# A change to a kernel

A Trainium2 kernel in Tile for eight cores. Each change is traced through the code before it is run; then its result is given, and at the end why.

## The inputs

From the reference program:

~~~python
D_MODEL = 1024
BATCH = 1
SEQ = 1024
DEPTH = 1
N_HEADS_A = 16
N_KV_A = 2
HEAD_DIM_A = 64
GROUP_A = N_HEADS_A // N_KV_A
CMP_BLOCK = 32
CMP_STRIDE = 16
CMP_HIDDEN = 128
SEL_BLOCK = 64
SEL_TOPK = 16
WINDOW = 512
Q_BLOCK = 128
N_HEADS_R = 4
KEY_DIM_R = 128
VAL_DIM_R = 256
RET_CHUNK = 128
D_FF = ((8 * D_MODEL + 767) // 768) * 256
ROPE_THETA = 10000.0
EPS = 1e-6
NEG = -1e30
BIG = 1e9
W_Q_A = N_HEADS_A * HEAD_DIM_A
W_KV_A = 3 * 2 * N_KV_A * HEAD_DIM_A
W_G_A = 3 * N_HEADS_A
W_Q_R = N_HEADS_R * KEY_DIM_R
W_K_R = N_HEADS_R * KEY_DIM_R
W_V_R = N_HEADS_R * VAL_DIM_R
W_G_R = N_HEADS_R * VAL_DIM_R
W_MERGE = 2 * D_MODEL
IN_WIDTHS = (W_Q_A, W_KV_A, W_G_A, W_Q_R, W_K_R, W_V_R, W_G_R, W_MERGE)
IN_SPLITS = tuple(int(v) for v in np.cumsum(IN_WIDTHS)[:-1])
N_IN = sum(IN_WIDTHS)
kernel_name = "nsa_retention_gated_hybrid_block"
_drawn_inputs = setup_float32
def setup_float32(seed: int = 0) -> dict:
    key = jax.random.key(0)
    ks = jax.random.split(key, 20)
    f32 = jnp.float32
    L = DEPTH
    nrm = lambda k, shape, s: jax.random.normal(k, shape, f32) * s
    gain = lambda k: 1.0 + 0.1 * jax.random.normal(k, (L, D_MODEL), f32)
    cmp_in = CMP_BLOCK * HEAD_DIM_A
    return {
        "x": jax.random.normal(ks[0], (BATCH, SEQ, D_MODEL), f32),
        "g_pre_mix": gain(ks[1]),
        "w_in": nrm(ks[2], (L, D_MODEL, N_IN), D_MODEL ** -0.5),
        "cmp_pos_k": nrm(ks[3], (L, CMP_BLOCK, HEAD_DIM_A), 0.1),
        "cmp_w1_k": nrm(ks[4], (L, cmp_in, CMP_HIDDEN), cmp_in ** -0.5),
        "cmp_w2_k": nrm(ks[5], (L, CMP_HIDDEN, HEAD_DIM_A), CMP_HIDDEN ** -0.5),
        "cmp_pos_v": nrm(ks[6], (L, CMP_BLOCK, HEAD_DIM_A), 0.1),
        "cmp_w1_v": nrm(ks[7], (L, cmp_in, CMP_HIDDEN), cmp_in ** -0.5),
        "cmp_w2_v": nrm(ks[8], (L, CMP_HIDDEN, HEAD_DIM_A), CMP_HIDDEN ** -0.5),
        "w_branch_a": nrm(ks[9], (L, N_HEADS_A * HEAD_DIM_A, D_MODEL), (N_HEADS_A * HEAD_DIM_A) ** -0.5),
        "w_branch_b": nrm(ks[10], (L, N_HEADS_R * VAL_DIM_R, D_MODEL), (N_HEADS_R * VAL_DIM_R) ** -0.5),
        "w_out": nrm(ks[11], (L, D_MODEL, D_MODEL), D_MODEL ** -0.5),
        "g_post_mix": gain(ks[12]),
        "g_pre_ffn": gain(ks[13]),
        "w_ffn_gate": nrm(ks[14], (L, D_MODEL, D_FF), D_MODEL ** -0.5),
        "w_ffn_up": nrm(ks[15], (L, D_MODEL, D_FF), D_MODEL ** -0.5),
        "w_ffn_down": nrm(ks[16], (L, D_FF, D_MODEL), D_FF ** -0.5),
        "g_post_ffn": gain(ks[17]),
    }
def setup_float32(seed=0):
    import zlib
    import numpy as np
    out = dict(_drawn_inputs(seed))
    spreads = {}
    factors = {'cmp_pos_k': 8.0}
    for name, (base, spread) in spreads.items():
        noise = np.random.default_rng([zlib.crc32(name.encode()), seed]).standard_normal(out[name].shape)
        drawn = base * np.exp(spread * noise) if base else spread * noise
        out[name] = __import__('jax').numpy.asarray(drawn.astype(out[name].dtype))
    for name, factor in factors.items():
        out[name] = (out[name] * factor).astype(out[name].dtype)
    return out
def setup_inputs():
    return {k: jnp.asarray(v).astype(jnp.bfloat16) for k, v in setup_float32(0).items()}
~~~

## The kernel

This version passes the check below. Parts that the changes do not touch are left out, as marked.

~~~python
from contextlib import ExitStack
import numpy as np
import ml_dtypes
import concourse.bass as bass
import concourse.tile as tile
from concourse.kernels.custom_comms.operand import DstId, remote_transfer
from concourse.libnrt import PhysicalAddress, get_dma_mask_from_physical, logical_to_physical_core_id
from concourse import mybir
BF = mybir.dt.bfloat16
F32 = mybir.dt.float32
ACT = mybir.ActivationFunctionType
ALU = mybir.AluOpType
AX = mybir.AxisListType
GROUPS = [list(range(8))]
NPBF = ml_dtypes.bfloat16
S = 1024
D = 1024
P = 128
KT = 8
NT = 8
# ... lines 21 to 34 left out
def _tables():
    pos = np.arange(S, dtype=np.float64)
# ... lines 37 to 67 left out
    t = np.arange(S)
    valid = (n[None, :] * 16 + 31 <= t[:, None]) & (n[None, :] < 63)
    mc = np.where(valid, 0.0, NEG)
    mcq = mc.reshape(NT, P, 64).transpose(1, 0, 2)
    mcq = np.concatenate([mcq, np.broadcast_to(m_edge_q[:, None], (P, NT, P))], 2).reshape(P, NT * 192)
    mck = np.full((P, NT, P), NEG)
    mck[:64] = mc.T.reshape(64, NT, P)
    mck = mck.reshape(P, NT * P)
# ... lines 76 to 89 left out
def kernel(tc, ins, outs):
# ... lines 91 to 97 left out
    w_in = ins["w_in"][0].rearrange("(k p) c -> p k c", p=P)
    pid = nc.sync.partition_id()
    grp = nc.sync.snap(pid // 4)
    tg = nc.sync.snap(pid % 4)
    half = nc.sync.snap(pid % 2)
    with ExitStack() as es:
        ENG = mybir.EngineType
        es.enter_context(tc.manual_schedule(engines={ENG.PE, ENG.DVE, ENG.Activation, ENG.Pool}))
# ... lines 106 to 115 stand in the diff
        at = aes.enter_context(tc.sbuf_pool(name="at", bufs=1))
        tmp = aes.enter_context(tc.sbuf_pool(name="atmp", bufs=2))
        fr = fes.enter_context(tc.sbuf_pool(name="fr", bufs=1))
        ftm = fes.enter_context(tc.sbuf_pool(name="ftm", bufs=2))
        tc.swap_default_side()
        nhalf = con.tile([P, 1], F32, name="nhalf")
        nc.gpsimd.memset(nhalf[:], -0.5)
        x2 = []
        for t in range(2):
            xt = fr.tile([P, D], BF, name="x2_%d" % t)
            nc.sync.dma_start(out=xt[:], in_=x[bass.ds(tg * 256 + t * P, P), :])
            x2.append(xt)
# ... lines 128 to 153 left out
        def load(out, in_):
# ... lines 155 to 157 left out
            stream.append(d)
        def wload(pool, src):
            t = pool.tile([P, 8, 1024], BF, name="wch")
            for k in range(src.shape[1]):
                load(t[:, k, 0:src.shape[2]], src[:, k, :])
# ... lines 163 to 172 left out
        load_qk(256, O_KR + grp * 256)
        mcm = at.tile([P, NT * 192 + NT * P], BF, name="mcm")
        load(mcm[:], d_mc[:, :])
        mcq = mcm[:, 0:NT * 192]
        mck = mcm[:, NT * 192:]
        for k in (0, 2, 4, 6):
            load(c1[:, k:k + 2, 512:1024], w_in[:, k:k + 2, bass.ds(O_VR + grp * 512, 512)])
        xown = con.tile([P, D], BF, name="xown")
# ... lines 181 to 191 stand in the diff
        warm_up(7)
        ks_a = at.tile([67, S], BF, name="ks_a")
        kw_a = at.tile([67, S], BF, name="kw_a")
        kcm_a = at.tile([67, P], BF, name="kcm_a")
        kcmh = at.tile([P, 64], BF, name="kcmh")
        vc_n = at.tile([P, 65], BF, name="vc_n")
        kvs = fr.tile([P, 772], BF, name="kvs")
        for b, t in ((0, kcm_a), (1, ks_a), (2, kw_a)):
# ... lines 200 to 205 left out
        nc.gpsimd.memset(vc_n[:], 0.0)
        nc.gpsimd.memset(vc_n[0:64, 64:65], 1.0)
        h2 = fr.tile([P, KT, 256], BF, name="h2")
# ... lines 209 to 211 left out
        kvr = at.tile([P, 4, 772], BF, name="kvr")
        qT = at.tile([P, S], BF, name="qT")
# ... lines 214 to 216 left out
        cc = ces.enter_context(tc.collective(replica_groups=GROUPS, shared_outs=[kvr[:], qT[:], rrv[:], vrv[:]], sems=4))
        passed = cc.remote_sem_update_broadcast(cc.sems[3]).ins
        def to_group(n, pieces, outs_):
            for arm in tc.SwitchCoreId([ENG.Pool]):
# ... lines 221 to 223 left out
                for m in range(4):
# ... lines 225 to 229 left out
                    for q, (dst, src) in enumerate(ps):
                        mask = sum(1 << e for e in range(4 * m + q * w, 4 * m + (q + 1) * w))
                        assert mask & free == mask
                        sends.append(remote_transfer(dst_ids=[DstId(rid=pa.rid, pnc=pa.pnc)], dma_engine_mask=mask, remote_sem=cc.sems[n].sem, src=src, dst=dst))
                cc.remote_dma_fused(sends)
            cc.wait_inc(cc.sems[n], 16, acquire=outs_)
        def rms_r(src, junk):
            ss = sm.tile([P, 1], F32, name="ss")
            nc.scalar.activation(out=junk, in_=src, func=ACT.Square, accum_out=ss[:])
            r = sm.tile([P, 1], F32, name="r")
            nc.vector.tensor_scalar(out=r[:], in0=ss[:], scalar1=1.0 / D, scalar2=EPS, op0=ALU.mult, op1=ALU.add)
            r2 = sm.tile([P, 1], F32, name="r2")
# ... lines 242 to 248 stand in the diff
        rr = [rms_r(x2[t][:], h2[:, 4 * t:4 * t + 4, :].rearrange("p a b -> p (a b)")) for t in range(2)]
        for t in range(2):
            nc.vector.tensor_scalar_mul(out=x2[t][:], in0=x2[t][:], scalar1=rr[t][:])
        for t in range(2):
            norm_t(x2[t], h2[:, :, t * P:(t + 1) * P], gpre[:, 0:8])
            if t == 0:
                warm_up(2)
        def pair(w, col, scale):
            pz = ps2.tile([P, 2, 256], F32, name="pz", tag="sp")
            for u in range(2):
                for k in range(KT):
                    nc.tensor.matmul(pz[:, u, :], w[:, k, col + u * P:col + (u + 1) * P], h2[:, k, :], start=(k == 0), stop=(k == KT - 1))
            zb = ftm.tile([P, 2, 256], BF, name="zb")
# ... lines 262 to 268 stand in the diff
            t2 = ftm.tile([P, 2, 256], BF, name="t2")
            nc.vector.tensor_mul(t2[:], pr[:], cs[:, 2 * tbl + 1, :].unsqueeze(1).to_broadcast([P, 2, 256]))
            return t1, t2
        def q_out(j, zb):
            t1, t2 = rope(zb, 0, r64)
            nc.vector.tensor_add(qsnd[:, 2 * j:2 * j + 2, :], t1[:], t2[:])
# ... lines 275 to 296 stand in the diff
        nc.vector.tensor_add(kvs[:, 256:512], t1[:, 1, :], t2[:, 1, :])
        to_group(0, lambda m, s_: [(kvr[:, s_, :], kvs[:])], [kvr[:]])
        zq0 = pair(c0, 256, 0.125)
        zq1 = pair(c0, 512, 0.125)
        q_out(0, zq0)
# ... lines 302 to 312 stand in the diff
                nc.tensor.matmul(pbz[a][:], cw1[lo:lo + 64, l, :], posT[lo:lo + 64, l:l + 1], start=(l == 0), stop=(l == 31))
        hb = at.tile([P, 2], F32, name="hb")
        for a in range(2):
            nc.vector.tensor_copy(hb[:, a:a + 1], pbz[a][:])
        def v4(t):
            return t.rearrange("p (a b) -> p a b", a=4)
        kcT = at.tile([P, 64, 16], BF, name="kcT")
        ksh = at.tile([P, S], BF, name="ksh")
        kwh = at.tile([P, S], BF, name="kwh")
        qa = at.tile([67, 2, S], BF, name="qa")
# ... lines 323 to 329 stand in the diff
                src = kcT[lo:lo + 64, 0:63, l] if l < 16 else kcT[lo:lo + 64, 1:64, l - 16]
                nc.tensor.matmul(ph[a][:], cw1[lo:lo + 64, l, :], src, start=(l == 0), stop=(l == 31))
        zr1 = pair(c1, 256, 1.0)
        hx = at.tile([P, 2, 63], F32, name="hx")
        for a in range(2):
            nc.vector.tensor_scalar_add(out=hx[:, a, :], in0=ph[a][:], scalar1=hb[:, a:a + 1])
        hq = at.tile([P, 2, 63], F32, name="hq")
        nc.vector.tensor_mul(hq[:], hx[:], hx[:])
        nc.vector.tensor_scalar(out=hq[:], in0=hq[:], scalar1=0.044715, scalar2=1.0, op0=ALU.mult, op1=ALU.add)
        nc.vector.tensor_mul(hq[:], hq[:], hx[:])
        hth = at.tile([P, 2, 63], F32, name="hth")
        nc.scalar.activation(out=hth[:], in_=hq[:], func=ACT.Tanh, scale=float(np.sqrt(2.0 / np.pi)))
# ... lines 342 to 350 stand in the diff
        nc.vector.tensor_scalar_mul(out=kcmh[64:128, 0:63], in0=pk[:], scalar1=0.5)
        nc.vector.tensor_scalar_mul(out=vc_n[0:63, 0:64], in0=pk2[:], scalar1=0.5)
        for h in range(2):
            nc.vector.tensor_copy(qa[0:64, h, :], qT[64 * h:64 * h + 64, :])
        hTo = con.tile([P, KT, P], BF, name="hTo")
        rsend = con.tile([P, NT, P], BF, name="rsend")
        ysend = con.tile([P, NT, P], BF, name="ysend")
# ... lines 358 to 364 stand in the diff
        own = []
        def own_stats():
            own.append(rms_r(xown[:], x2[0][:]))
# ... lines 368 to 374 stand in the diff
            return ins[name][0].rearrange("(k p) c -> p k c", p=P)
        ret_t = {}
# ... lines 377 to 384 stand in the diff
            inn = tmp.tile([P, P], BF, name="inn")
            nc.vector.tensor_mul(inn[:], pi, rt[:, 0:P])
            qs = kn = None
            if i > 0:
                qs = tmp.tile([P, P], BF, name="qs")
                nc.gpsimd.tensor_tensor(out=qs[:], in0=qr_i, in1=rt[:, P:2 * P], op=ALU.mult)
# ... lines 391 to 407 stand in the diff
                    nc.vector.scalar_tensor_tensor(out=R[:], in0=R[:], scalar=rt[:, 2 * P + 1:2 * P + 2], in1=pu, op0=ALU.mult, op1=ALU.add)
                nc.scalar.copy(out=Rb[:], in_=R[:])
        nms = []
        for b in range(2):
            nm = at.tile([P, 2, 67], BF, name="nm%d" % b)
            nc.gpsimd.memset(nm[:], 0.0)
            nms.append(nm)
        def j_first(i):
            return max(0, i - 4)
        def max_pass(i):
            qsl = slice(i * P, (i + 1) * P)
            W = (i + 1) * P
            j0 = j_first(i)
            nm = nms[i % 2]
            pmx = tmp.tile([P, 2, 4], F32, name="pmx")
            segs = []
            for u, c in enumerate(range(0, W, 512)):
                n = min(512, W - c)
                o = nm[:, :, 65:66] if W <= 512 else pmx[:, :, u:u + 1]
                segs.append([(ks_a, ksh, c, n, mdq if c + n == W else None, n - P, o)])
            cmp_seg = (kcm_a, kcmh, 0, 64, mcq[:, i * 192:i * 192 + (192 if i > j0 + 3 else 64)], 0, nm[:, :, 64:65])
            if i - j0 == 4:
                segs.append([(kw_a, kwh, (j0 + 1) * P, 512, mdq, 384, pmx[:, :, 2:3])])
                segs.append([cmp_seg, (kw_a, kwh, j0 * P, P, True, 0, pmx[:, :, 3:4])])
            else:
                segs.append([(kw_a, kwh, 0, W, mdq, W - P, nm[:, :, 66:67])])
                segs.append([cmp_seg])
            def step(seg):
                ps = ps2.tile([P, 2, 512], F32, name="smx", tag="sp")
                b = 0
                for ka, kh, c, n, mk, mo, o in seg:
                    if mk is not None and mk is not True:
                        mw = mk.shape[1]
                        for h in range(2):
                            nc.tensor.matmul(ps[:, h, b + mo:b + mo + mw], ident, mk, start=True, stop=False, skip_group_check=True)
                    nc.tensor.matmul(ps[:, 0, b:b + n], qT[0:64, qsl], ka[0:64, c:c + n], start=(mk is None), stop=True, skip_group_check=True)
                    nc.tensor.matmul(ps[:, 1, b:b + n], qT[64:128, qsl], kh[64:128, c:c + n], start=(mk is None), stop=True, skip_group_check=True)
                    b += n
                b = 0
# ... lines 447 to 471 stand in the diff
                for u, (ka, j, mk) in enumerate(gr_):
                    nc.tensor.matmul(st[:, u], ka[:, j * P:(j + 1) * P], qa[:, :, qsl], start=True, stop=(mk != 3))
                    if mk == 3:
                        nc.tensor.matmul(st[:, u], ident, mck[:, qsl].unsqueeze(1).to_broadcast([P, 2, P]), start=False, stop=True)
                nc.scalar.activation(out=pt_all[:, g0:g0 + len(gr_)], in_=st[:, 0:len(gr_)], func=ACT.Exp)
                for u, (ka, j, mk) in enumerate(gr_):
                    v = pt_all[:, g0 + u]
                    if mk == 1:
                        nc.gpsimd.affine_select(out=v, in_=v, compare_op=ALU.is_ge, fill=0.0, base=0, pattern=[[0, 2], [1, P]], channel_multiplier=-1)
                    elif mk == 2:
# ... lines 482 to 497 stand in the diff
            po = pos.pop(i)
            sm6 = sm.tile([P, 3, 2], F32, name="sm6")
            nc.vector.tensor_scalar_max(out=sm6[:], in0=po[:, :, :, 64], scalar1=1e-30)
            rc6 = sm.tile([P, 3, 2], F32, name="rc6")
            nc.vector.reciprocal(rc6[:], sm6[:])
            sc6 = sm.tile([P, 3, 2], F32, name="sc6")
            nc.vector.tensor_mul(sc6[:], rc6[:], vrv[:, i // 2, (i % 2) * 134 + 128:(i % 2) * 134 + 134].rearrange("p (h b) -> p b h", b=3))
            yv = tmp.tile([P, 6, 64], BF, name="yv")
            nc.vector.tensor_tensor(out=yv[:], in0=po[:].rearrange("p b h d -> p (b h) d")[:, :, 0:64],
                                    in1=sc6[:].rearrange("p b h -> p (b h)").unsqueeze(2).to_broadcast([P, 6, 64]), op=ALU.mult)
            yvs[i] = yv
# ... lines 509 to 515 stand in the diff
        thm = con.tile([P, 16, P], BF, name="thm")
        sg = con.tile([P, D], BF, name="sg")
        def merge_gate(j):
# ... lines 519 to 525 stand in the diff
                    nc.tensor.matmul(pz[:, u, :], wm[f // 8][:, k, (f % 8) * P:(f % 8 + 1) * P], hTo[:, k, :], start=(k == 0), stop=(k == KT - 1))
                if u == 3:
                    nc.scalar.activation(out=thm[:, j * 4:(j + 1) * 4, :], in_=pz[:], func=ACT.Tanh, scale=0.5)
            return [lambda u=u: step(u) for u in range(4)]
        def ret_gate(hf):
# ... lines 531 to 537 stand in the diff
                if u == 3:
                    th = tmp.tile([P, 512], BF, name="th")
                    nc.scalar.activation(out=th[:], in_=pz[:], func=ACT.Tanh, scale=0.5)
                    nc.vector.scalar_tensor_tensor(out=sg[:, hf * 512:(hf + 1) * 512], in0=th[:], scalar=1.0, in1=pz[:], op0=ALU.add, op1=ALU.mult)
            return [lambda u=u: step(u) for u in range(4)]
        ret_all = con.tile([P, 8, P], BF, name="ret_all")
        yaT = con.tile([P, 8, P], BF, name="yaT")
        yr = con.tile([P, D], BF, name="yr")
        yrT = con.tile([P, KT, P], BF, name="yrT")
        ret_n = []
        def ret_stats():
            for h in range(4):
                rv = ret_all[:, 2 * h:2 * h + 2, :].rearrange("p a b -> p (a b)")
# ... lines 551 to 554 left out
                rs = sm.tile([P, 1], F32, name="rs")
                nc.vector.tensor_scalar(out=rs[:], in0=mv[:, 1:2], scalar1=EPS, scalar2=4.0, op0=ALU.add, op1=ALU.mult)
                rs2 = sm.tile([P, 1], F32, name="rs2")
                nc.gpsimd.tensor_tensor(out=rs2[:], in0=rs[:], in1=nhalf[:], op=ALU.pow)
                ret_n.append((rv, mv, rs2))
        def ret_gated(h):
            rv, mv, rs2 = ret_n[h]
            rn = tmp.tile([P, 256], BF, name="rn")
# ... lines 563 to 618 stand in the diff
                fes.close()
                wp2 = es.enter_context(tc.sbuf_pool(name="wp2", bufs=2, reuse_waits="tile"))
                wgr = wload(wp, w_in[:, :, O_GR:O_GR + 1024])
                wm = [wload(wp, w_in[:, :, O_M + j * 1024:O_M + (j + 1) * 1024]) for j in range(2)]
                wb = wload(wp, rows("w_branch_b"))
                wa = wload(wp, rows("w_branch_a"))
                up_d, gate_d, down_d = rows("w_ffn_up"), rows("w_ffn_gate"), rows("w_ffn_down")
                fcol = half * (HT * P)
                wgu0 = [wload(wp2, d[:, :, bass.ds(fcol, 1024)]) for d in (gate_d, up_d)]
                fill = ret_gate(0) + ret_gate(1) + merge_gate(0) + merge_gate(1) + merge_gate(2) + merge_gate(3)
# ... lines 629 to 644 stand in the diff
        for n, d in enumerate((gate_d, up_d)):
            for k in (0, 4):
                load(wgu1[:, k:k + 4, n * 384:n * 384 + 384], d[:, k:k + 4, bass.ds(fcol + 1024, 384)])
        wd = [wload(wp, down_d[:, bass.ds(half * HT, 8), :])]
        aes.close()
        tmp = es.enter_context(tc.sbuf_pool(name="tmp2", bufs=2, reuse_waits="tile"))
        con = es.enter_context(tc.sbuf_pool(name="back", bufs=1, reuse_waits="tile"))
        gpm = con.tile([P, D], BF, name="gpm")
# ... lines 653 to 655 left out
        mixT = con.tile([P, KT, P], BF, name="mixT")
        mb = con.tile([P, KT, P], F32, name="mb")
        def branch(w, src, j, gate0, dst):
            pb_ = ps2.tile([P, 4, P], F32, name="pb_", tag="sp")
            for u in range(4):
                f = j * 4 + u
                for k in range(KT):
                    nc.tensor.matmul(pb_[:, u, :], w[:, k, f * P:(f + 1) * P], src[:, k, :], start=(k == 0), stop=(k == KT - 1))
# ... lines 664 to 666 left out
        wd.append(wload(wp, down_d[:, bass.ds(half * HT + 8, HT - 8), :]))
        for j in range(2):
            ma = tmp.tile([P, 4, P], F32, name="ma")
            branch(wa, yaT, j, 0, ma[:])
            nc.vector.tensor_add(mixT[:, j * 4:j * 4 + 4, :], ma[:], mb[:, j * 4:j * 4 + 4, :])
        def rms_halves(hs, scale, eps):
            ss = sm.tile([P, 2], F32, name="ss2")
            for n, h_ in enumerate(hs):
# ... lines 675 to 683 left out
        def post(pz, gb, res, dst):
            r = rms_halves(pz, 1.0 / D, 4 * EPS)
            t0 = tmp.tile([P, 512], BF, name="t0")
            nc.vector.scalar_tensor_tensor(out=t0[:], in0=pz[0], scalar=r[:], in1=gb[:, 0:512], op0=ALU.mult, op1=ALU.mult)
            u1 = tmp.tile([P, 512], BF, name="u1")
            nc.scalar.activation(out=u1[:], in_=pz[1], func=ACT.Copy, scale=r[:])
            nc.vector.tensor_add(dst[:, 0:512], t0[:], res[:, 0:512])
# ... lines 691 to 697 stand in the diff
        x1 = con.tile([P, D], BF, name="x1")
        post([p[:] for p in pmx], gpm, xown, x1)
        hT2 = [con.tile([P, KT + 1, P], BF, name="hT_own"), con.tile([P, KT + 1, P], BF, name="hT_oth")]
        fT2 = [con.tile([P, HT, P], BF, name="fT%d" % n) for n in range(2)]
        psnd = con.tile([P, D], BF, name="psnd")
        prcv = con.tile([P, D], BF, name="prcv")
        xg = [con.tile([P, 2, D], BF, name="xg%d" % n) for n in range(4)]
        ces = ExitStack()
        cc3 = ces.enter_context(tc.collective(replica_groups=GROUPS, shared_outs=[hT2[1][:], prcv[:]] + [t[:] for t in xg], sems=6))
        def to_partner(n, out, in_):
            for arm in tc.SwitchCoreId([mybir.EngineType.Pool], n=128):
                me = arm.pa.phys
                to = PhysicalAddress.from_phys(me ^ 1)
                cc3.remote_dma(out, in_, remote_sem=cc3.sems[n], pid=to.pnc, routing_id=to.rid, dma_engine_mask=get_dma_mask_from_physical(me, me ^ 1))
            cc3.wait_inc(cc3.sems[n], 16, acquire=[out])
        pth = [ps2.tile([P, 4, P], BF, name="pth%d" % n, tag="sp") for n in range(2)]
        for k in range(KT):
            nc.tensor.transpose(pth[k // 4][:, k % 4, :], x1[:, k * P:(k + 1) * P], ident)
        nc.vector.tensor_tensor(out=hT2[0][:, 0:4, :], in0=pth[0][:], in1=gpre[:, 8:12].unsqueeze(2).to_broadcast([P, 4, P]), op=ALU.mult)
        nc.vector.tensor_tensor(out=hT2[0][:, 4:8, :], in0=pth[1][:], in1=gpre[:, 12:16].unsqueeze(2).to_broadcast([P, 4, P]), op=ALU.mult)
        r2 = rms_halves([x1[:, 0:512], x1[:, 512:1024]], 1.0 / D, EPS)
        diag = con.tile([P, P], BF, name="diag")
        nc.vector.tensor_scalar_mul(out=diag[:], in0=ident, scalar1=r2[:])
# ... lines 721 to 727 stand in the diff
        def gate_up(n, f0, cnt, between=None):
            pgu = ps2.tile([P, 2, 4, P], F32, name="pgu", tag="sp")
            for a in range(2):
                for u in range(cnt):
                    f = f0 + u
                    for k in range(KT):
                        w = wgu0[a][:, k, f * P:(f + 1) * P] if f < 8 else wgu1[:, k, a * 384 + (f - 8) * P:a * 384 + (f - 7) * P]
                        nc.tensor.matmul(pgu[:, a, u, :], w, hT2[n][:, k, :], start=(k == 0), stop=(k == KT - 1))
                if between is not None:
                    between()
                    between = None
            rb = hT2[n][:, KT:KT + 1, :].to_broadcast([P, cnt, P])
            gs = tmp.tile([P, 2, 4, P], BF, name="gs")
            for a in range(2):
                nc.vector.tensor_tensor(out=gs[:, a, 0:cnt], in0=pgu[:, a, 0:cnt], in1=rb, op=ALU.mult)
            th = tmp.tile([P, 4, P], BF, name="thf")
            nc.scalar.activation(out=th[:, 0:cnt], in_=gs[:, 0, 0:cnt], func=ACT.Tanh, scale=0.5)
            gu = tmp.tile([P, 4, P], BF, name="gu")
# ... lines 746 to 752 stand in the diff
                    w = wd[0][:, k, hs] if k < 8 else wd[1][:, k - 8, hs]
                    nc.tensor.matmul(pf[hf][:], fT2[n][:, k, :], w, start=(k == 0), stop=(k == HT - 1 and extra is None))
                if extra is not None:
                    nc.tensor.matmul(pf[hf][:], ident, extra[:, hs], start=False, stop=True)
            return pf
        gate_up(0, 0, 4, factor)
        gate_up(1, 0, 4)
# ... lines 760 to 762 left out
        pf = down(1)
        nc.scalar.copy(out=psnd[:, 0:512], in_=pf[0][:])
        nc.vector.tensor_copy(psnd[:, 512:1024], pf[1][:])
        to_partner(1, prcv[:], psnd[:])
        gate_up(0, 8, 3)
        pf = down(0, prcv)
        xo = con.tile([P, D], BF, name="xo")
        post([p[:] for p in pf], gpf, x1, xo)
        for arm in tc.SwitchCoreId([ENG.Pool]):
# ... lines 772 to 774 left out
            if rank:
                to = PhysicalAddress.from_phys(phys(0))
                cc3.remote_dma(xg[rank // 2][:, rank % 2, :], xo[:], remote_sem=cc3.sems[2 + rank // 2], pid=to.pnc, routing_id=to.rid, dma_engine_mask=get_dma_mask_from_physical(me, phys(0)))
            else:
                for g_ in range(4):
                    inc = sum(get_dma_mask_from_physical(phys(r), me).bit_count() for r in (2 * g_, 2 * g_ + 1) if r)
                    cc3.wait_inc(cc3.sems[2 + g_], inc, acquire=[xg[g_][:]])
# ... lines 782 to 789 left out
~~~

## The check

Each version is built for the chip and then run in the instruction-level simulator with its race detector on. The run must end, and the outputs must be finite and agree with the reference within bounds. A version can fail by a data race, a semaphore race, a deadlock, NaN or inf, wrong values, a read of memory that it has not written, or a refusal by the build. The simulator fills memory that was never written with NaN and refuses most reads of bytes that still belong to an earlier tile. Tile gives a tile its slot at its first write; tiles of one tag take their slots in the order in which the code first writes them, while other ready work may be reordered; a deadlock over slots is found when the kernel is built. The race detector takes semaphore waits and drains, with what follows from them, as order. Queue order serves between TensorE's matmuls and transposes, except in the row-tile case below; on another engine it does not order a compute instruction's write after an earlier compute instruction's read, whatever the distance. It also counts as data races, when nothing orders them, two engines on one PSUM bank and 32-partition quadrant, reads included; two matmuls from different row tiles of one tiling mode into one bank and quadrant; and two Pool instructions in which different Q7 cores both read or both write the same 16 partitions, the cores being counted from each operand's start partition. A wait on an engine's compute instruction covers its earlier compute instructions. Most reads of SBUF or PSUM bytes last written under another tensor's name are refused, padding included.

## Change 1, to the kernel above

~~~diff
--- before.py
+++ after.py
@@ -106,10 +106,13 @@
         con = es.enter_context(tc.sbuf_pool(name="con", bufs=1))
         wp = es.enter_context(tc.sbuf_pool(name="wp", bufs=5))
         sm = es.enter_context(tc.sbuf_pool(name="sm", bufs=4))
-        ps1 = es.enter_context(tc.psum_pool(name="ps1", bufs=2))
-        ps2 = es.enter_context(tc.psum_pool(name="ps2", bufs=2))
-        psf = es.enter_context(tc.psum_pool(name="psf", bufs=1))
-        pso = es.enter_context(tc.psum_pool(name="pso", bufs=1))
+        ps2 = es.enter_context(tc.psum_pool(name="ps2", bufs=3))
+        psa = es.enter_context(tc.psum_pool(name="psa", bufs=1))
+        psb = es.enter_context(tc.psum_pool(name="psb", bufs=1))
+        turn = []
+        def mm(shape, dt, name):
+            turn.append(0)
+            return (psa if len(turn) % 2 else psb).tile(shape, dt, name=name, tag="mm")
         aes = ExitStack()
         fes = ExitStack()
         tc.swap_default_side()
@@ -181,11 +184,11 @@
         load(xown[:], x[bass.ds(tg * 256 + grp * P, P), :])
         rt = con.tile([P, 2 * P + 2], F32, name="rt")
         load(rt[:], d_rt[bass.ds(pid, 1), :, :].rearrange("a p f -> (a p) f"))
-        pg = ps1.tile([P, 16], BF, name="pg", tag="mm")
+        pg = mm([P, 16], BF, "pg")
         nc.tensor.transpose(pg[:], gn[:], ident[0:16, 0:16])
         gpre = con.tile([P, 16], F32, name="gpre")
         nc.vector.tensor_copy(gpre[:], pg[:])
-        warm = ps1.tile([P, 512], F32, name="warm", tag="mm")
+        warm = mm([P, 512], F32, "warm")
         def warm_up(n):
             for _ in range(n):
                 nc.tensor.matmul(warm[:], ident, mats[:, 0:512], start=True, stop=True)
@@ -242,7 +245,7 @@
             nc.gpsimd.tensor_tensor(out=r2[:], in0=r[:], in1=nhalf[:], op=ALU.pow)
             return r2
         def norm_t(xs, dst, gcol):
-            pt = ps1.tile([P, KT, P], BF, name="pt", tag="mm")
+            pt = mm([P, KT, P], BF, "pt")
             for k in range(KT):
                 nc.tensor.transpose(pt[:, k, :], xs[:, k * P:(k + 1) * P], ident)
             nc.vector.tensor_tensor(out=dst, in0=pt[:], in1=gcol.unsqueeze(2).to_broadcast([P, KT, P]), op=ALU.mult)
@@ -262,7 +265,7 @@
             nc.scalar.mul(out=zb[:], in_=pz[:], mul=scale)
             return zb
         def rope(zb, tbl, rot):
-            pr = ps1.tile([P, 2, 256], F32, name="pr", tag="mm")
+            pr = mm([P, 2, 256], F32, "pr")
             nc.tensor.matmul(pr[:], rot, zb[:], start=True, stop=True)
             t1 = ftm.tile([P, 2, 256], BF, name="t1")
             nc.vector.tensor_mul(t1[:], zb[:], cs[:, 2 * tbl, :].unsqueeze(1).to_broadcast([P, 2, 256]))
@@ -275,22 +278,22 @@
         def r_out(j, zb):
             t1, t2 = rope(zb, 1, r128)
             nc.vector.tensor_add(rsnd[:, :, j * 256:(j + 1) * 256], t1[:], t2[:])
-        def v_out(t, pool, tag):
-            pz = pool.tile([P, 512], F32, name="pzv", tag=tag)
+        def v_out(t):
+            pz = ps2.tile([P, 512], F32, name="pzv", tag="sp")
             for k in range(KT):
                 nc.tensor.matmul(pz[:], h2[:, k, t * P:(t + 1) * P], c1[:, k, 512:1024], start=(k == 0), stop=(k == KT - 1))
             nc.scalar.copy(out=vsnd[:, :, t, 0:128], in_=pz[:].rearrange("p (s c) -> p s c", s=4))
-        def kv_nat(t, pool, tag):
-            pz = pool.tile([P, 152], F32, name="pzn", tag=tag)
+        def kv_nat(t):
+            pz = ps2.tile([P, 152], F32, name="pzn", tag="sp")
             for k in range(KT):
                 nc.tensor.matmul(pz[:], h2[:, k, t * P:(t + 1) * P], c0[:, k, 768:920], start=(k == 0), stop=(k == KT - 1))
             nc.vector.tensor_copy(kvs[:, 512 + t * 130:512 + (t + 1) * 130].rearrange("p (o d) -> p o d", o=2)[:, :, 0:64], pz[:, 0:128].rearrange("p (o d) -> p o d", o=2))
             th = ftm.tile([P, 24], F32, name="thga")
             nc.scalar.activation(out=th[:], in_=pz[:, 128:152], func=ACT.Tanh, scale=0.5)
             nc.vector.tensor_scalar(out=vsnd[:, :, t, 128:134], in0=th[:].rearrange("p (s c) -> p s c", s=4), scalar1=0.5, scalar2=0.5, op0=ALU.mult, op1=ALU.add)
-        kv_nat(0, psf, "fl")
+        kv_nat(0)
         zkv = pair(c0, 0, 1.0)
-        kv_nat(1, pso, "pov")
+        kv_nat(1)
         t1, t2 = rope(zkv, 0, r64)
         nc.scalar.copy(out=kvs[64:128, 0:256], in_=zkv[64:128, 0, :])
         nc.vector.tensor_add(kvs[0:64, 0:256], t1[0:64, 0, :], t2[0:64, 0, :])
@@ -302,11 +305,11 @@
         q_out(1, zq1)
         to_group(1, lambda m, s_: [(qT[:, s_ * 256:(s_ + 1) * 256], qsnd[:, m, :])], [qT[:]])
         zr0 = pair(c1, 0, 1.0)
-        pp = ps1.tile([P, 32], BF, name="pp", tag="mm")
+        pp = mm([P, 32], BF, "pp")
         nc.tensor.transpose(pp[:], pn[:].rearrange("l a d -> l (a d)"), ident[0:32, 0:32])
         posT = at.tile([P, 32], BF, name="posT")
         nc.vector.tensor_copy(posT[:], pp[:])
-        pbz = [ps1.tile([P, 1], F32, name="pbz%d" % a, tag="mm") for a in range(2)]
+        pbz = [mm([P, 1], F32, "pbz%d" % a) for a in range(2)]
         for l in range(32):
             for a in range(2):
                 lo = 64 * a
@@ -323,7 +326,7 @@
         nc.vector.tensor_copy(v4(kcT[:].rearrange("p n m -> p (n m)")), kvr[:, :, 0:256])
         nc.vector.tensor_copy(v4(ks_a[0:64, :]), kvr[0:64, :, 256:512])
         nc.vector.tensor_copy(v4(ksh[64:128, :]), kvr[0:64, :, 256:512])
-        ph = [ps1.tile([P, 63], F32, name="ph%d" % a, tag="mm") for a in range(2)]
+        ph = [mm([P, 63], F32, "ph%d" % a) for a in range(2)]
         for l in range(32):
             for a in range(2):
                 lo = 64 * a
@@ -342,9 +345,9 @@
         nc.vector.tensor_copy(v4(kw_a[0:64, :]), kvr[64:128, :, 256:512])
         hid = at.tile([P, 2, 63], BF, name="hid")
         nc.vector.scalar_tensor_tensor(out=hid[:], in0=hth[:], scalar=1.0, in1=hx[:], op0=ALU.add, op1=ALU.mult)
-        pk = ps1.tile([64, 63], F32, name="pk", tag="mm")
+        pk = mm([64, 63], F32, "pk")
         nc.tensor.matmul(pk[:], cw2[:, 0, :], hid[:, 0, :], start=True, stop=True)
-        pk2 = ps1.tile([63, 64], F32, name="pk2", tag="mm")
+        pk2 = mm([63, 64], F32, "pk2")
         nc.tensor.matmul(pk2[:], hid[:, 1, :], cw2[:, 1, :], start=True, stop=True)
         nc.vector.tensor_copy(v4(kwh[64:128, :]), kvr[64:128, :, 256:512])
         nc.vector.tensor_scalar_mul(out=kcm_a[0:64, 0:63], in0=pk[:], scalar1=0.5)
@@ -358,7 +361,7 @@
         R = at.tile([P, P], F32, name="R")
         Rb = at.tile([P, P], BF, name="Rb")
         def rest_v1():
-            v_out(1, pso, "pov")
+            v_out(1)
             to_group(2, lambda m, s_: [(rrv[:, s_, :], rsnd[:, m // 2, :]), (vrv[:, s_, :], vsnd[:, m].rearrange("p t f -> p (t f)"))], [rrv[:], vrv[:]])
             cc.wait_inc(cc.sems[3], passed.remote_sem_inc(), acquire=[vrv[:]])
             ces.close()
@@ -368,7 +371,7 @@
         def own_norm():
             nc.vector.tensor_scalar_mul(out=x2[0][:], in0=xown[:], scalar1=own[0][:])
             norm_t(x2[0], hTo[:], gpre[:, 0:8])
-        extras = [lambda: r_out(0, zr0), lambda: v_out(0, psf, "fl"), lambda: r_out(1, zr1), rest_v1, own_norm]
+        extras = [lambda: r_out(0, zr0), lambda: v_out(0), lambda: r_out(1, zr1), rest_v1, own_norm]
         def slot(i):
             return 4 * (i % 2) + i // 2
         def rows(name):
@@ -377,8 +380,8 @@
         def retention_a(i):
             o = (i % 2) * P
             qr_i, kr_i = rrv[:, i // 2, o:o + P], rrv[:, i // 2, 256 + o:256 + o + P]
-            ra = ps1.tile([P, 4, P], F32, name="ra", tag="mm")
-            pi, pu, pkt = ra[:, 0, :], ra[:, 1, :], ra[:, 2, :].bitcast(BF)[:, 0:P]
+            ra = psa.tile([P, 2, P], F32, name="ra", tag="mm")
+            pi, pkt = ra[:, 0, :], ra[:, 1, :].bitcast(BF)[:, 0:P]
             nc.tensor.matmul(pi, kr_i, qr_i, start=True, stop=True)
             if i < NT - 1:
                 nc.tensor.transpose(pkt, kr_i, ident)
@@ -391,17 +394,19 @@
             if i < NT - 1:
                 kn = tmp.tile([P, P], BF, name="kn")
                 nc.scalar.activation(out=kn[:], in_=pkt, func=ACT.Copy, scale=rt[:, 2 * P:2 * P + 1])
-            ret_t[i] = (pu, inn, qs, kn)
+            ret_t[i] = (inn, qs, kn)
         def retention_b(i):
-            pu, inn, qs, kn = ret_t.pop(i)
+            inn, qs, kn = ret_t.pop(i)
             vr_i = vrv[:, i // 2, (i % 2) * 134:(i % 2) * 134 + P]
-            po = ps1.tile([P, P], F32, name="po", tag="mm")
-            nc.tensor.matmul(po[:], inn[:], vr_i, start=True, stop=(i == 0))
+            rb = psa.tile([P, 2, P], F32, name="rb", tag="mm")
+            po, pu = rb[:, 0, :], rb[:, 1, :]
+            nc.tensor.matmul(po, inn[:], vr_i, start=True, stop=(i == 0))
             if i > 0:
-                nc.tensor.matmul(po[:], qs[:], Rb[:], start=False, stop=True)
-            nc.scalar.copy(out=rsend[:, slot(i), :], in_=po[:])
+                nc.tensor.matmul(po, qs[:], Rb[:], start=False, stop=True)
             if i < NT - 1:
                 nc.tensor.matmul(pu, kn[:], vr_i, start=True, stop=True)
+            nc.scalar.copy(out=rsend[:, slot(i), :], in_=po)
+            if i < NT - 1:
                 if i == 0:
                     nc.vector.tensor_copy(R[:], pu)
                 else:
@@ -447,25 +452,26 @@
                 for ka, kh, c, n, mk, mo, o in seg:
                     nc.vector.tensor_reduce(out=o, in_=ps[:, :, b:b + n], axis=AX.X, op=ALU.max, negate=True)
                     b += n
-            def last():
+            def combine():
                 if W > 512:
                     nc.vector.tensor_tensor(out=nm[:, :, 65:67], in0=pmx[:, :, 0::2], in1=pmx[:, :, 1::2], op=ALU.min)
                 if i == 0:
                     nc.vector.tensor_scalar_min(out=nm[:, :, 64:65], in0=nm[:, :, 64:65], scalar1=1e29)
-                pm = ps1.tile([67, 2, P], BF, name="pm", tag="mm")
+            def put():
+                pm = psa.tile([67, 2, P], BF, name="pm", tag="mm")
                 for h in range(2):
                     nc.tensor.transpose(pm[:, h, :], nm[:, h, :], ident)
                 nc.scalar.copy(out=qa[64:67, :, qsl], in_=pm[64:67, :, :])
-            return [lambda sg_=sg_: step(sg_) for sg_ in segs] + [last]
+            return [lambda sg_=sg_: step(sg_) for sg_ in segs] + [combine, put]
         pts = {}
         def scores(i):
             qsl = slice(i * P, (i + 1) * P)
             j0 = j_first(i)
-            tiles = [(ks_a, j, 1 if j == i else 0) for j in range(i + 1)]
-            tiles += [(kw_a, j, 1 if j == i else (2 if j == i - 4 else 0)) for j in range(j0, i + 1)]
-            tiles += [(kcm_a, 0, 3)]
+            tiles = [(kw_a, i, 1), (ks_a, i, 1), (kcm_a, 0, 3)]
+            tiles += [(kw_a, j, 2 if j == i - 4 else 0) for j in range(j0, i)]
+            tiles += [(ks_a, j, 0) for j in range(i)]
             pt_all = tmp.tile([P, 14, 2, P], BF, name="pt_all")
-            pts[i] = pt_all
+            pts[i] = pt_all, [[u for u, t in enumerate(tiles) if t[0] is ka] for ka in (kcm_a, ks_a, kw_a)], tiles
             def step(g0):
                 gr_ = tiles[g0:g0 + 4]
                 st = ps2.tile([P, 4, 2, P], F32, name="st", tag="sp")
@@ -482,16 +488,14 @@
                         nc.gpsimd.affine_select(out=v, in_=v, compare_op=ALU.is_gt, fill=0.0, base=0, pattern=[[0, 2], [-1, P]], channel_multiplier=1)
             return [lambda g0=g0: step(g0) for g0 in range(0, len(tiles), 4)]
         def values(i):
-            pt_all = pts.pop(i)
-            j0 = j_first(i)
-            ncmp = i + 1 + i - j0 + 1
-            po = pso.tile([P, 3, 2, 65], F32, name="pov")
-            for h in range(2):
-                for j in range(i + 1):
-                    nc.tensor.matmul(po[:, 1, h, :], pt_all[:, j, h, :], kvr[:, j // 2, 512 + (j % 2) * 130:577 + (j % 2) * 130], start=(j == 0), stop=(j == i))
-                for j in range(j0, i + 1):
-                    nc.tensor.matmul(po[:, 2, h, :], pt_all[:, i + 1 + j - j0, h, :], kvr[:, j // 2, 577 + (j % 2) * 130:642 + (j % 2) * 130], start=(j == j0), stop=(j == i))
-                nc.tensor.matmul(po[:, 0, h, :], pt_all[:, ncmp, h, :], vc_n[:], start=True, stop=True)
+            pt_all, us, tiles = pts.pop(i)
+            po = psb.tile([P, 3, 2, 65], F32, name="pov", tag="mm")
+            for b in (0, 2, 1):
+                for h in range(2):
+                    for u in us[b]:
+                        j = tiles[u][1]
+                        v = vc_n[:] if b == 0 else kvr[:, j // 2, 447 + b * 65 + (j % 2) * 130:512 + b * 65 + (j % 2) * 130]
+                        nc.tensor.matmul(po[:, b, h, :], pt_all[:, u, h, :], v, start=(u == us[b][0]), stop=(u == us[b][-1]))
             pos[i] = po
         pos = {}
         def weigh(i):
@@ -509,7 +513,7 @@
         yvs = {}
         def y_out(i):
             yv = yvs.pop(i)
-            py = ps1.tile([P, P], F32, name="py", tag="mm")
+            py = psa.tile([P, P], F32, name="py", tag="mm")
             for b in range(3):
                 nc.tensor.matmul(py[:], yv[:, 2 * b:2 * b + 2, :].rearrange("p h d -> p (h d)"), ident, start=(b == 0), stop=(b == 2))
             nc.scalar.copy(out=ysend[:, slot(i), :], in_=py[:])
@@ -519,7 +523,7 @@
             box = []
             def step(u):
                 if u == 0:
-                    box.append(psf.tile([P, 4, P], F32, name="pm4", tag="fl"))
+                    box.append(psb.tile([P, 4, P], F32, name="pm4", tag="mm"))
                 pz = box[0]
                 f = j * 4 + u
                 for k in range(KT):
@@ -531,7 +535,7 @@
             box = []
             def step(u):
                 if u == 0:
-                    box.append(psf.tile([P, 512], F32, name="pgr", tag="fl"))
+                    box.append(psb.tile([P, 512], F32, name="pgr", tag="mm"))
                 pz = box[0]
                 for k in (2 * u, 2 * u + 1):
                     nc.tensor.matmul(pz[:], hTo[:, k, :], wgr[:, k, hf * 512:(hf + 1) * 512], start=(k == 0), stop=(k == KT - 1))
@@ -563,56 +567,57 @@
             nc.vector.tensor_scalar(out=rn[:], in0=rv, scalar1=mv[:, 0:1], scalar2=rs2[:], op0=ALU.subtract, op1=ALU.mult)
             nc.vector.tensor_mul(yr[:, h * 256:(h + 1) * 256], rn[:], sg[:, h * 256:(h + 1) * 256])
         def yr_t():
-            ptr = ps1.tile([P, KT, P], BF, name="ptr", tag="mm")
+            ptr = ps2.tile([P, KT, P], BF, name="ptr", tag="sp")
             for k in range(KT):
                 nc.tensor.transpose(ptr[:, k, :], yr[:, k * P:(k + 1) * P], ident)
             nc.scalar.copy(out=yrT[:], in_=ptr[:])
         segs = max_pass(0)
         segs[0]()
+        extras.pop(0)()
         segs[1]()
-        extras.pop(0)()
         segs[2]()
         extras.pop(0)()
+        segs[3]()
         own_stats()
-        segs[3]()
+        segs[4]()
         fill = list(extras)
-        gates = None
         rets = {2: [0, 1], 3: [2, 3], 4: [4, 5], 5: [6, 7]}
         for i in range(NT):
-            a_, b_ = scores(i), (max_pass(i + 1) if i + 1 < NT else [])
-            last = b_.pop() if b_ else None
-            r_ = list(rets.get(i, []))
+            a_, b_ = scores(i), (max_pass(i + 1) if i + 1 < NT else [None, None])
+            combine, put = b_[-2:]
+            b_ = b_[:-2]
+            todo = []
+            for r in rets.get(i, []):
+                todo += [lambda r=r: retention_a(r), lambda r=r: retention_b(r)]
+            if i > 0:
+                todo.insert(min(2, len(todo)), lambda: y_out(i - 1))
             for n in range(max(len(a_), len(b_))):
+                if n < len(b_):
+                    b_[n]()
                 if n < len(a_):
                     a_[n]()
-                if n in (1, 2) and fill:
+                if todo:
+                    todo.pop(0)()
+                if n > 0 and fill:
                     fill.pop(0)()
-                if n < len(b_):
-                    b_[n]()
-                if n == 0 and r_:
-                    retention_a(r_[0])
-                if n == 0 and i > 0:
-                    weigh(i - 1)
-                if n == 2 and len(r_) > 1:
-                    retention_b(r_[0])
-                    retention_a(r_[1])
-                    r_.pop(0)
                 if i == 7 and n == 0:
+                    cc2.wait_inc(cc2.sems[0], a2a_inc, acquire=[ret_all[:]])
                     ret_stats()
                 if i == 7 and n > 1:
                     ret_gated(2 * n - 4)
                     ret_gated(2 * n - 3)
-            if r_:
-                retention_b(r_[0])
-            if fill:
-                fill.pop(0)()
-            if i > 0:
-                y_out(i - 1)
-            if last:
-                last()
-            values(i)
+            if combine:
+                combine()
+            while todo:
+                todo.pop(0)()
+                if fill and todo:
+                    fill.pop(0)()
             if fill and i > 1:
                 fill.pop(0)()
+            values(i)
+            if put:
+                put()
+            weigh(i)
             if i == 1:
                 for f in fill:
                     f()
@@ -629,16 +634,14 @@
             if i == 3:
                 cc2 = ces.enter_context(tc.collective(replica_groups=GROUPS, shared_outs=[ret_all[:], yaT[:]], sems=2))
                 def a2b(n, out, in_):
-                    inc = cc2.remote_dma_broadcast_einops(out, in_, remote_sem=cc2.sems[n], rearrange="R p S f -> S p R f")
-                    cc2.wait_inc(cc2.sems[n], inc, acquire=[out])
+                    return cc2.remote_dma_broadcast_einops(out, in_, remote_sem=cc2.sems[n], rearrange="R p S f -> S p R f")
             if i == 5:
-                a2b(0, ret_all[:], rsend[:])
+                a2a_inc = a2b(0, ret_all[:], rsend[:])
         for f in fill:
             f()
-        weigh(NT - 1)
+        y_out(NT - 1)
+        cc2.wait_inc(cc2.sems[1], a2b(1, yaT[:], ysend[:]), acquire=[yaT[:]])
         yr_t()
-        y_out(NT - 1)
-        a2b(1, yaT[:], ysend[:])
         ces.close()
         wo = wload(wp, rows("w_out"))
         wgu1 = wp.tile([P, 8, 1024], BF, name="wch")
@@ -691,7 +694,7 @@
             t1 = tmp.tile([P, 512], BF, name="tt1")
             nc.vector.tensor_mul(t1[:], u1[:], gb[:, 512:1024])
             nc.vector.tensor_add(dst[:, 512:1024], t1[:], res[:, 512:1024])
-        pmx = [psf.tile([P, 512], F32, name="pmx0", tag="fl"), pso.tile([P, 512], F32, name="pmx1", tag="pov")]
+        pmx = [psa.tile([P, 512], F32, name="pmx0", tag="mm"), psb.tile([P, 512], F32, name="pmx1", tag="mm")]
         for hf in range(2):
             for k in range(KT):
                 nc.tensor.matmul(pmx[hf][:], mixT[:, k, :], wo[:, k, hf * 512:(hf + 1) * 512], start=(k == 0), stop=(k == KT - 1))
@@ -721,7 +724,7 @@
         ones = con.tile([P, P], BF, name="ones")
         nc.gpsimd.memset(ones[:], 1.0)
         def factor():
-            pr2 = psf.tile([P, P], F32, name="pr2", tag="fl")
+            pr2 = psa.tile([P, P], F32, name="pr2", tag="mm")
             nc.tensor.matmul(pr2[:], ones[:], diag[:], start=True, stop=True)
             nc.scalar.copy(out=hT2[0][:, KT, :], in_=pr2[:])
             to_partner(0, hT2[1][:], hT2[0][:])
@@ -746,7 +749,7 @@
             nc.vector.tensor_mul(gu[:, 0:cnt], gs[:, 0, 0:cnt], gs[:, 1, 0:cnt])
             nc.vector.scalar_tensor_tensor(out=fT2[n][:, f0:f0 + cnt, :], in0=th[:, 0:cnt], scalar=1.0, in1=gu[:, 0:cnt], op0=ALU.add, op1=ALU.mult)
         def down(n, extra=None):
-            pf = [psf.tile([P, 512], F32, name="pf0", tag="fl"), pso.tile([P, 512], F32, name="pf1", tag="pov")]
+            pf = [psa.tile([P, 512], F32, name="pf0", tag="mm"), psb.tile([P, 512], F32, name="pf1", tag="mm")]
             for hf in range(2):
                 hs = slice(hf * 512, (hf + 1) * 512)
                 for k in range(HT):
~~~

### Trace

1. The hunks, in order.
- Pools: `ps1`, `psf`, `pso` go. `ps2` gets three buffers, `psa` and `psb` one each. `mm()` alternates psa and psb under tag "mm".
- `pg`, `warm`, `pt`, `pr`, `pp`, `pbz`, `ph`, `pk`, `pk2` move to `mm()`.
- `v_out` and `kv_nat` move to ps2 "sp".
- `retention_a`/`retention_b`: `pu` moves from `ra` to a new `rb`, both in psa. The `rsend` copy follows the `pu` matmul.
- `max_pass` returns `combine` and `put` in place of `last`; `pm` is in psa.
- `scores` reorders its tiles, and `values` indexes by the lists in `us`; `pov` is in psb.
- `py` is in psa; the gate tiles `pm4` and `pgr` are in psb; `ptr` is in ps2.
- The main loop is reordered: `todo`, an earlier `weigh`, a later wait for `ret_all`.
- `a2b` returns its increment. The tail puts `y_out(NT - 1)` first and waits for `yaT` before `yr_t`.
- `pmx`, `pr2` and `pf` move to psa/psb.

2. Does PSUM still fit? The largest "sp" tiles are `smx` [P,2,512] F32, `st` [P,4,2,P] F32 and `pgu`, each 4096 bytes, two banks. Three buffers make six; psa and psb add one each. The total is eight of eight. The largest "mm" tiles are 2048 bytes (`pt` BF 8*128*2, `pm4` 4*128*4); `pov` is 3*2*65*4 = 1560. It fits.

3. The alternation, counted: pg 1 a, warm 2 b, pt(0) 3 a, pt(1) 4 b, rope(zkv) 5 a, q_out 6 b and 7 a, pp 8 b, pbz 9 a and 10 b, ph 11 a and 12 b, pk 13 a, pk2 14 b, r_out(0) 15 a, r_out(1) 16 b, own_norm 17 a. Is `warm` still needed when pt(1) takes psb? `warm_up(2)` stands under `if t == 0`, after norm_t(0) and before norm_t(1), so the printed uses of `warm` end before pt(1).

4. pbz0/pbz1 and ph0/ph1 interleave over l, with row tiles at 0 and 64. The PSUM page of the Trainium skill says two row tiles must not write one bank and quadrant together. Each pair lies one in psa and one in psb, so the banks differ. With one buffer per pool, both can be alive at once. `hb` reads pbz before ph is written, and `hx` reads ph before pk and pk2.

5. retention_a: `ra` is [P,2,P] F32, 1 KiB. `pi` is row 0; `pkt` is row 1 bitcast to BF, its first 128 elements. At i=7 no transpose runs and `pkt` is not read. DVE reads pi and ACT reads pkt in one bank, but they belong to one tile, whose same-bank accesses by two engines Tile serialises.

6. retention_b: can the `pu` matmul with start=True ruin `po` in the same bank? On PE the order is po start, po accumulate with stop, then pu. The start clears bits, not data, and po's sum is complete. At i=0 po is one matmul with stop=True. ACT's read of `po` and DVE's read of `pu` share a tile, so they are ordered. `Rb` is read by PE before the closing `nc.scalar.copy(out=Rb[:]...)`. `rb` waits for `ra` to be released; ra's readers inn and kn come earlier in the code and do not wait on rb.

7. The sharpest question is psb with one buffer. A gate tile lives from step u=0 to u=3, one step per pop of `fill`. If `values(i)` falls between those steps, `pov` waits for a release that stands behind it in PE order, a cycle. So the pops must be counted.
- max_pass(0) has three segs plus combine and put, so `segs[4]` exists. Two extras are popped before the loop; three remain.
- i=0: three score tiles give one step; max_pass(1) gives three. At n=1 r_out(1), at n=2 rest_v1. r_out(1)'s psb tile closes inside one call.
- i=1: five tiles, two steps; three max steps. n=0 y_out(0); n=1 own_norm. Fill is empty; then 24 gate steps are created.
- i=2: seven tiles, two steps; max_pass(3) three. todo is [a0, b0, y1, a1, b1]. Pops at n=1 and n=2 make two; after a1 `fill and todo` is true, three; after b1 it is false; `if fill and i > 1` makes four.
- i=3: nine tiles, three steps; max_pass(4), W=640, has 2+2=4. Pops at n=1,2,3 make three; todo keeps only b3, so none is added; the last makes four.
- i=4: 11 tiles, three steps; four max steps; four pops. i=5: 12 tiles, three and four; four pops.
- i=6: 13 tiles, four and four; three plus one.
- i=7: 14 tiles, four steps, no max steps (`[None, None][:-2]` is empty); three plus one.
Six iterations take 24 pops, and every `values(i)` meets a completed gate tile. The cycle does not form.

8. Does `pov` in turn hold up the next gate? `weigh(i)` now directly follows `values(i)` and `put`, and reads it on DVE before any later pop. Its gate columns come from `vrv`; for i=0, rest_v1 with its `acquire` ran at n=2 of the same iteration. So vrv is there.

9. psa in the loop: ra, rb, py, ra, rb, then pm. Each is read inside the call that writes it, or before the next psa tile starts. `todo.insert(min(2, len(todo)), ...)` puts y_out after the first b, never between a and b; the fill step popped between a1 and b1 at i=2 uses psb. own_norm's pt at i=1 n=1 follows py. The late-bound `i` in the y_out lambda is harmless, because the list is emptied in the same iteration.

10. scores: the cmp tile is now u=2 of the first group. Its two matmuls (stop=False, then start=False) are consecutive, so u=3's start in the same bank comes after its sum is complete. Window tiles j0..i-1 carry mask 2 only where j == i-4; the diagonal tiles carry mask 1. Coverage equals the old lists.

11. values: for b=1 the slice is 447+65=512 to 577, for b=2 577 to 642, plus 130 for odd j; this matches the removed lines. `us` for b=0,1,2 names kcm, ks, kw. Groups run one at a time for each (b, h), start on the first u and stop on the last, so no start clears an open sum.

12. max_pass: `combine` reads `pmx` columns 0 to 3, all written by then, and stands after the n loop; `put` transposes nm later and uses psa. For i+1=1..3 nothing reads pmx. qa[64:67] for i+1 is written before scores(i+1).

13. The deferred wait: `a2a_inc = a2b(0, ...)` runs at the end of i=5, when rb7 has written the last `rsend` slot. The wait on `cc2.sems[0]` stands at i=7, n=0, immediately before `ret_stats()`, with `acquire=[ret_all[:]]`. No printed line reads ret_all between. sems[0] and sems[1] each have one send and one wait, so no other increment can meet either. Every core sends before its own wait, so no ring of waits arises.

14. Tail: y_out(7) writes the last ysend slot before `a2b(1, ...)`; yaT is acquired before `branch(wa, yaT...)`. `yr` is complete, as ret_gated runs 0,1 at n=2 and 2,3 at n=3, with sg finished at i=3.

15. Early lifetimes: `fes.close()` at i=1 follows own_norm, the last use of x2[0], and rest_v1, which sends vsnd and rsnd. `yv` lives from weigh(i) to y_out(i) in the next iteration, one at a time against two buffers.

16. Back end: pmx in psa and psb is read by `post` before pr2 (psa) and pf. The two `pth` tiles need two of the three sp slots. pr2 is copied out inside `factor`, before pf. The waits run forward in code order.

17. No fault found. The riskiest new access is `pov` sharing psb's single slot with the four-step gate tiles; `if fill and i > 1:` with the guarded pop in `while todo:` closes it at four pops per iteration. Left-out helper lines and the collective's treatment of a deferred wait leave a small doubt. The forecast is that the version passes.

Verdict before the run: it passes the check (chance of passing: 86 in 100).

### Result

The version passed the check.

## Why change 1 passed

A near version read memory that it had not written, or went out of bounds:

~~~text
concourse.bass_interp.WorkerFailure: Worker process crashed during simulation: 5 (exit code 1), 6 (exit code 1), 7 (exit code 1), 8 (exit code 1)
Worker 5 raised RuntimeError: Attempt to read data for sbuf tensor qa_1491 (id: 61) accessed memory that's partially uninitialized
(The other workers' errors are in this exception's `raised`, and on stderr.)
~~~

From that version to this one:

~~~diff
--- before.py
+++ after.py
@@ -580,4 +580,5 @@
         segs[3]()
         own_stats()
+        segs[4]()
         fill = list(extras)
         rets = {2: [0, 1], 3: [2, 3], 4: [4, 5], 5: [6, 7]}
~~~

The easiest place to break is the split of `last` into `combine` and `put`. The `qa[64:67, :, qsl]` write, which `last` used to make, now sits only in `put`.

Inside the loop `if put:` calls it for blocks 1 to 7. Block 0 is prepared by hand before the loop. There `max_pass(0)` has W = 128, one key segment, one window segment and one compressed segment, so the returned list is three steps, `combine` (index 3) and `put` (index 4). The rule comes from the code: every entry must be called before `scores(0)`, whose matmul takes all 67 rows of `qa[:, :, qsl]` as its moving operand.

The near version lacks only `segs[4]()`. Rows 64 to 66 of `qa` for columns 0 to 127 then have no writer, while rows 0 to 63 are filled by the `tensor_copy` from `qT`. That agrees with the message, "sbuf tensor qa_1491" and "partially uninitialized". The reader is likely the first score matmul; the message does not name it.

The other main risk, `pov` and the four-step gate tiles sharing psb's one slot, is closed by four pops of `fill` in each of iterations 2 to 7, which take all 24.

On a chip. No chip run of this version is shown, and a pass in the simulator leaves that open.

The trace in hindsight. The forecast was right. Step 7's recount decided the slot question: 24 gate steps, four per iteration, none open at `values(i)`. On the near version's fault the trace is thin: step 7 counts "three segs plus combine and put, so `segs[4]` exists", but step 12 closes the `qa` rows only for i+1, and block 0 is never tied to the `segs[4]()` call. Step 17 named the psb slot as the riskiest access instead. The doubt about the deferred `ret_all` wait is settled: `cc2.wait_inc` only declares a count, and reads after it, in `ret_stats()`, wait. Step 3 rested on printed uses of `warm`, with some lines left out; the pass leaves no conflict there in the simulator.

To carry over. When one closing step of a returned list is split in two, check every caller that indexes the list by hand, and find who writes each row that the first consumer reads.
